# A change to a kernel

A Trainium2 kernel in Tile. Each change is traced through the code before it is run; then its result is given, and at the end why.

## The inputs

From the reference program:

~~~python
D_MODEL = 2048
BATCH = 1
SEQ = 256
DEPTH = 1
CHUNK = 64
GLA_HEADS = 4
GLA_DK = 128
GLA_DV = 256
GLA_QK = GLA_HEADS * GLA_DK
GLA_V = GLA_HEADS * GLA_DV
GLA_LORA = 16
GLA_TAU = 16.0
RWKV_HEADS = 16
RWKV_HD = 64
RWKV_W = RWKV_HEADS * RWKV_HD
DECAY_LORA = 96
AAA_LORA = 96
GATE_LORA = 256
GN_EPS = 64e-5
N_BRANCH = 2
D_FF = 5632
NORM_EPS = 1e-6
GLA_SPLITS = (GLA_QK, GLA_QK, GLA_V, GLA_V, GLA_LORA)
GLA_IN = 2 * GLA_QK + 2 * GLA_V + GLA_LORA
RWKV_SPLITS = (RWKV_W, RWKV_W, RWKV_W, DECAY_LORA, AAA_LORA, GATE_LORA)
RWKV_IN = 3 * RWKV_W + DECAY_LORA + AAA_LORA + GATE_LORA
D_IN = GLA_IN + RWKV_IN + N_BRANCH * D_MODEL
BRANCH_IN = GLA_V + RWKV_W
kernel_name = "hybrid_gla_rwkv7_macaron_block"
_first_inputs = setup_inputs
_narrow_inputs = setup_inputs
~~~

The reference program's inputs, by name, type and shape:

~~~text
x: float32 [1, 256, 2048]
ffn1_norm: float32 [1, 2048]
ffn1_wg: float32 [1, 2048, 5632]
ffn1_wu: float32 [1, 2048, 5632]
ffn1_wd: float32 [1, 5632, 2048]
mix_norm: float32 [1, 2048]
w_in: float32 [1, 2048, 10704]
gla_w_a2: float32 [1, 16, 512]
gla_b_a: float32 [1, 512]
gla_gn_w: float32 [1, 256]
rwkv_mu: float32 [1, 3520]
rwkv_w0: float32 [1, 1024]
rwkv_w_w2: float32 [1, 96, 1024]
rwkv_a0: float32 [1, 1024]
rwkv_w_a2: float32 [1, 96, 1024]
rwkv_w_g2: float32 [1, 256, 1024]
rwkv_k_k: float32 [1, 1024]
rwkv_k_a: float32 [1, 1024]
rwkv_r_k: float32 [1, 16, 64]
rwkv_lnx_w: float32 [1, 1024]
rwkv_lnx_b: float32 [1, 1024]
gate_b: float32 [1, 4096]
w_branch: float32 [1, 2048, 2048]
w_out: float32 [1, 2048, 2048]
ffn2_norm: float32 [1, 2048]
ffn2_wg: float32 [1, 2048, 5632]
ffn2_wu: float32 [1, 2048, 5632]
ffn2_wd: float32 [1, 5632, 2048]
final_norm: float32 [2048]
~~~

## The kernel

This version passes the check below.

~~~python
import math
from contextlib import ExitStack, contextmanager
import numpy as np
import concourse.bacc as bacc
import concourse.bass as bass
import concourse.tile as tile
from concourse import mybir
from concourse._compat import with_exitstack
from concourse.bass_utils import run_bass_kernel_spmd
F32 = mybir.dt.float32
F32R = mybir.dt.float32r
U8 = mybir.dt.uint8
AF = mybir.ActivationFunctionType
ALU = mybir.AluOpType
AX = mybir.AxisListType
P = 128
SEQ = 256
D = 2048
D_FF = 5632
CH = 64
NB = 512
NT = SEQ // P
EPS = 1e-6
GN_EPS = 64e-5
DECAY = math.exp(-0.5)
Q_OFF, K_OFF, V_OFF, R_OFF, A_OFF = 0, 512, 1024, 2048, 3072
RR_OFF, RK_OFF, RV_OFF, LORA_OFF, GATE_OFF = 3088, 4112, 5136, 6160, 6608
C_ID, C_ME, C_MO, C_MI, C_EYE, C_BLK, C_SCAN, C_SEL = 0, 128, 192, 256, 320, 384, 512, 1024
C_MSK = 1026
C_N = C_MSK + 12 * 64
LEVELS = (1, 2, 4, 8, 16, 32)
R_F1, R_MIX, R_F2, R_W0, R_A0, R_KK, R_KA, R_RK = 0, 16, 32, 48, 56, 64, 72, 80
R_MUR, R_MUK, R_BA, R_MUW, R_MUA, R_MUG = 88, 96, 104, 108, 109, 110
R_N = 112
def constants():
    c = np.zeros((P, C_N), np.float32)
    i = np.arange(P)
    s = i % CH
    t = np.arange(CH)
    c[:, C_ID:C_ID + P] = np.eye(P)
    strict = (s[:, None] < t[None, :]).astype(np.float32)
    low = (i < CH)[:, None]
    c[:, C_ME:C_ME + CH] = np.where(low, -strict, strict)
    c[:, C_MO:C_MO + CH] = np.where(low, strict, -strict)
    c[:, C_MI:C_MI + CH] = s[:, None] <= t[None, :]
    c[:, C_EYE:C_EYE + CH] = s[:, None] == t[None, :]
    c[:, C_BLK:C_BLK + P] = (i[:, None] // CH) == (i[None, :] // CH)
    c[:, C_SCAN:C_SCAN + 512] = (np.arange(512) % CH != 0)[None, :]
    c[:, C_SEL:C_SEL + 2] = (i[:, None] // CH) == np.arange(2)[None, :]
    for n, w in enumerate(LEVELS):
        same = (s[:, None] // (2 * w)) == (t[None, :] // (2 * w))
        row = same & ((s[:, None] // w) % 2 == 1) & ((t[None, :] // w) % 2 == 0)
        col = same & ((s[:, None] // w) % 2 == 0) & ((t[None, :] // w) % 2 == 1)
        c[:, C_MSK + 2 * n * CH:C_MSK + (2 * n + 1) * CH] = row
        c[:, C_MSK + (2 * n + 1) * CH:C_MSK + (2 * n + 2) * CH] = col
    return c
@with_exitstack
def block_kernel(ctx, tc, A, out, dbg=None):
    nc = tc.nc
    PSUM, DRAM = bass.MemoryType.PSUM, bass.MemoryType.DRAM
    const = ctx.enter_context(tc.tile_pool(name="const", bufs=1))
    actp = ctx.enter_context(tc.tile_pool(name="actp", bufs=1))
    small = ctx.enter_context(tc.tile_pool(name="small", bufs=4))
    tiny = ctx.enter_context(tc.tile_pool(name="tiny", bufs=4))
    dram = ctx.enter_context(tc.tile_pool(name="dram", bufs=1, space=DRAM))
    pmm = ctx.enter_context(tc.tile_pool(name="pmm", bufs=4, space=PSUM))
    psm = ctx.enter_context(tc.tile_pool(name="psm", bufs=4, space=PSUM))
    cnt = [0]
    def nm(s):
        cnt[0] += 1
        return f"{s}_{cnt[0]}"
    def mk(pool, shape, tag, dtype=F32, bufs=None):
        return pool.tile(shape, dtype, tag=tag, name=nm(tag), bufs=bufs)
    def h2(shape):
        return mk(small, shape, "h2")
    def tn(shape, tag, bufs=2):
        return mk(tiny, shape, tag, bufs=bufs)
    def pst(shape):
        return mk(psm, shape, "ps")
    def tap(name, ap):
        if dbg and name in dbg:
            nc.sync.dma_start(dbg[name], ap)
    @contextmanager
    def phase(name):
        with tc.tile_pool(name=name, bufs=1, reuse_waits="tile") as pool:
            yield pool
    def mm(*args, **kw):
        tc.keep_in_program_order(nc.tensor.matmul(*args, **kw))
    def tr(*args):
        tc.keep_in_program_order(nc.tensor.transpose(*args))
    now, side = [0.0], []
    def later(gen, delay=0.0):
        side.append([now[0] + delay, len(side), gen])
    def step(task):
        wait = next(task[2], None)
        if wait is None:
            side.remove(task)
        else:
            task[0] = max(task[0], now[0] - 3.0) + wait
    def tick(us):
        now[0] += us
        for task in sorted(side, key=lambda a: a[0]):
            if task[0] <= now[0]:
                step(task)
    def drain(until=None):
        while side and not (until and until()):
            step(min(side, key=lambda a: a[0]))
    cst = const.tile([P, C_MSK], F32, name="cst")
    msk = const.tile([P, 2 * len(LEVELS), CH], U8, name="msk")
    vec = const.tile([P, R_N], F32, name="vec")
    nc.sync.dma_start(cst[:, 0:P], A["c_f32"][:, 0:P])
    ident = cst[:, C_ID:C_ID + P]
    eye = cst[:, C_EYE:C_EYE + CH]
    blk = cst[:, C_BLK:C_BLK + P]
    scanm = cst[:, C_SCAN:C_SCAN + 512]
    mu = A["rwkv_mu"][0]
    vec1 = const.tile([P, 16], F32, name="vec1")
    def first_vector(row1):
        nc.scalar.dma_start(row1, A["ffn1_norm"][0].rearrange("(r c) -> r c", c=P))
        pv = pst([P, 16])
        tr(pv, row1, ident[0:16, 0:16])
        nc.vector.tensor_copy(vec1, pv)
    def vectors(rows):
        nc.gpsimd.memset(rows, 0.0)
        for r0, src in (
            (R_MIX, A["mix_norm"][0]),
            (R_F2, A["ffn2_norm"][0]),
            (R_W0, A["rwkv_w0"][0]),
            (R_A0, A["rwkv_a0"][0]),
            (R_KK, A["rwkv_k_k"][0]),
            (R_KA, A["rwkv_k_a"][0]),
            (R_RK, A["rwkv_r_k"][0].rearrange("h d -> (h d)")),
            (R_MUR, mu[0:1024]),
            (R_MUK, mu[1024:2048]),
            (R_BA, A["gla_b_a"][0]),
            (R_MUG, mu[3264:3520]),
        ):
            v = src.rearrange("(r c) -> r c", c=P)
            nc.gpsimd.dma_start(rows[r0:r0 + v.shape[0], :], v)
        nc.gpsimd.dma_start(rows[R_MUW:R_MUW + 2, 0:96], mu[3072:3264].rearrange("(r c) -> r c", c=96))
        yield 60.0
        pv = pst([P, P])
        tr(pv[:, 0:R_N], rows[0:R_N, :], ident[0:R_N, 0:R_N])
        nc.vector.tensor_copy(vec, pv[:, 0:R_N])
    def col(r, n=P):
        if r < R_MIX:
            return vec1[0:n, r:r + 1]
        return vec[0:n, r:r + 1]
    wts = ctx.enter_context(tc.tile_pool(name="wts", bufs=3))
    loads = []
    def wtiles():
        return mk(wts, [P, 2, NB], "hi", F32R), mk(wts, [P, 2, NB], "lo", F32R)
    def wload(parts, width, tiles=wtiles):
        raw = mk(wts, [P, 4, NB], "raw")
        pieces = 2 if loads else 1
        for src, off, n in parts:
            for k in range(0, 4, 4 // pieces):
                k1 = k + 4 // pieces
                nc.sync.dma_start(raw[:, k:k1, off:off + n], src[k * P:k1 * P].rearrange("(k p) n -> p k n", p=P))
        if loads:
            loads.pop(0)()
        res = []
        for h in range(2):
            hi, lo = tiles()
            src = raw[:, 2 * h:2 * h + 2, 0:width]
            with tc.high_priority():
                nc.scalar.copy(hi[:, :, 0:width], src)
                nc.vector.tensor_sub(lo[:, :, 0:width], src, hi.bitcast(F32)[:, :, 0:width])
            for k in range(2):
                res.append((hi[:, k, 0:width], lo[:, k, 0:width]))
        return res
    def linear(xhl, nk, wsrc, width=NB, ps=None, kgs=None):
        ps = ps or [mk(pmm, [P, NB], "pm") for _ in range(NT)]
        for kg in kgs or range(nk // 4):
            for j, (hi, lo) in enumerate(wload(wsrc(kg * 4 * P), width)):
                kt = 4 * kg + j
                for t in range(NT):
                    xh, xl = xhl(kt, t)
                    o = ps[t][:, 0:width]
                    mm(o, xh, hi, start=kt == 0, stop=False)
                    mm(o, xh, lo, start=False, stop=False)
                    mm(o, xl, hi, start=False, stop=kt == nk - 1)
                tick(6 * width / 2400)
        return ps
    def linear_by_rows(xhl, nk, wsrc, spare, evacuate):
        ws = []
        tiles = (wtiles() if i < 3 else spare() for i in range(nk // 2))
        for t in range(NT):
            ps = mk(pmm, [P, NB], "pm")
            for kt in range(nk):
                if kt == len(ws):
                    ws += wload(wsrc(kt * P), NB, lambda: next(tiles))
                hi, lo = ws[kt]
                xh, xl = xhl(kt, t)
                mm(ps, xh, hi, start=kt == 0, stop=False)
                mm(ps, xh, lo, start=False, stop=False)
                mm(ps, xl, hi, start=False, stop=kt == nk - 1)
            evacuate(t, ps)
    def cols(w, c0, n=NB):
        return lambda r0: [(w[r0:r0 + 4 * P, c0:c0 + n], 0, n)]
    def rsqrt(dst, ss, scale, eps):
        v = tn(list(ss.shape), "rsv")
        h = tn(list(ss.shape), "rsh")
        nc.vector.tensor_scalar(v, ss, scale, eps, ALU.mult, ALU.add)
        nc.gpsimd.memset(h, -0.5)
        nc.gpsimd.tensor_tensor(dst, v, h, ALU.pow)
    def split(hi, lo, src):
        nc.scalar.copy(hi, src)
        nc.vector.tensor_sub(lo, src, hi.bitcast(F32))
    class Normed:
        def __init__(self, x, g0):
            self.x, self.g0, self.done = x, g0, 0
            self.part = tn([P, NT, 4], "part")
            self.rinv = tn([P, NT], "rinv")
            if g0 is not None:
                self.xh = mk(actp, [P, D // P, SEQ], "xh", F32R)
                self.xl = mk(actp, [P, D // P, SEQ], "xl", F32R)
        def stats(self, c, t0=0, t1=NT):
            for t in range(t0, t1):
                sq = h2([P, NB])
                nc.scalar.activation(sq, self.x[:, t, c * NB:(c + 1) * NB], AF.Square,
                                     accum_out=self.part[:, t, c:c + 1])
            if c == 3:
                ss = tn([P, t1 - t0], "ss")
                nc.vector.tensor_reduce(ss, self.part[:, t0:t1], AX.X, ALU.add)
                rsqrt(self.rinv[:, t0:t1], ss, 1.0 / D, EPS)
        def block(self, c):
            x, xh, xl = self.x, self.xh, self.xl
            for kt in range(4 * c, 4 * c + 4, 2):
                yield 1.0
                ps = pst([P, 2, SEQ])
                for j in range(2):
                    for t in range(NT):
                        tr(ps[:, j, t * P:(t + 1) * P], x[:, t, (kt + j) * P:(kt + j + 1) * P], ident)
                for j in range(2):
                    g = col(self.g0 + kt + j)
                    nc.scalar.activation(xh[:, kt + j, :], ps[:, j, :], AF.Copy, scale=g)
                    nc.vector.scalar_tensor_tensor(
                        xl[:, kt + j, :], ps[:, j, :], g, xh.bitcast(F32)[:, kt + j, :], ALU.mult, ALU.subtract)
            self.stats(c)
            self.done += 1
        def __call__(self, kt, t):
            drain(lambda: self.done > kt // 4)
            return self.xh[:, kt, t * P:(t + 1) * P], self.xl[:, kt, t * P:(t + 1) * P]
    def transposed(srcs, hi, lo):
        for t in range(NT):
            yield 2.0
            ps = pst([P, 4, P])
            for j in range(4):
                tr(ps[:, j, :], srcs[t][:, j * P:(j + 1) * P], ident)
            split(hi[:, :, t * P:(t + 1) * P], lo[:, :, t * P:(t + 1) * P], ps)
    def of(tiles):
        def get(kt, t):
            drain(lambda: len(tiles) > kt // 4)
            hi, lo = tiles[kt // 4]
            return hi[:, kt % 4, t * P:(t + 1) * P], lo[:, kt % 4, t * P:(t + 1) * P]
        return get
    def ffn(pool, x, xT, wg, wu, wd, then, by_rows=None):
        for b0, nb in ((0, 4), (4, 4), (8, 3)):
            hid = []
            def hidden(hs):
                hi, lo = mk(pool, [P, 4, SEQ], "hid", F32R, 12), mk(pool, [P, 4, SEQ], "hid", F32R, 12)
                yield from transposed(hs, hi, lo)
                hid.append((hi, lo))
            for b in range(b0, b0 + nb):
                pg = linear(xT, 16, cols(wg, b * NB))
                pu = linear(xT, 16, cols(wu, b * NB))
                hs = []
                for t in range(NT):
                    s = h2([P, NB])
                    nc.scalar.activation(s, pg[t], AF.Silu, scale=xT.rinv[:, t:t + 1])
                    nc.vector.scalar_tensor_tensor(s, pu[t], xT.rinv[:, t:t + 1], s, ALU.mult, ALU.mult)
                    hs.append(s)
                later(hidden(hs))
            xhl = of(hid)
            for c in range(D // NB):
                w = cols(wd[b0 * NB:(b0 + nb) * NB], c * NB)
                if by_rows and b0 == 8 and c == 3:
                    def evacuate(t, ps):
                        xs = x[:, t, 3 * NB:]
                        nc.vector.scalar_tensor_tensor(xs, ps, 0.5, xs, ALU.mult, ALU.add)
                        by_rows(t)
                    def spare():
                        return [mk(pool, [P, 4, SEQ], "hid", F32R, 12).rearrange("p (k a) n -> p k (a n)", k=2) for _ in range(2)]
                    linear_by_rows(xhl, 4 * nb, w, spare, evacuate)
                    break
                pd = linear(xhl, 4 * nb, w)
                for t in range(NT):
                    xs = x[:, t, c * NB:(c + 1) * NB]
                    nc.vector.scalar_tensor_tensor(xs, pd[t], 0.5, xs, ALU.mult, ALU.add)
                if b0 == 8:
                    then(c)
    xd = dram.tile([P, NT, D], F32, name="xd")
    with phase("f1") as f1:
        x = mk(f1, [P, NT, D], "x")
        def xload(c):
            cs = slice(c * NB, (c + 1) * NB)
            for t in range(NT):
                nc.sync.dma_start(x[:, t, cs], A["x"][0, t * P:(t + 1) * P, cs])
        xload(0)
        loads.extend(lambda c=c: xload(c) for c in range(1, 4))
        first_vector(mk(f1, [16, P], "row1"))
        later(vectors(mk(f1, [P, P], "rows")))
        n1 = Normed(x, R_F1)
        for c in range(4):
            later(n1.block(c), 5.0 * c - 3.0)
        n2 = []
        def to_mixer(c):
            if not n2:
                n2.append(Normed(x, R_MIX))
            later(n2[0].block(c), 1.5)
        ffn(f1, x, n1, A["ffn1_wg"][0], A["ffn1_wu"][0], A["ffn1_wd"][0], to_mixer)
        nc.sync.dma_start(cst[:, P:C_MSK], A["c_f32"][:, P:C_MSK])
        mf = mk(f1, [P, 2 * len(LEVELS), CH], "hid", F32, 12)
        nc.gpsimd.dma_start(mf.rearrange("p a b -> p (a b)"), A["c_f32"][:, C_MSK:C_N])
        nc.vector.tensor_copy(msk, mf)
        tap("x1", x)
        nc.gpsimd.dma_start(xd, x)
        xT = n2[0]
        rinv = xT.rinv
        w_in = A["w_in"][0]
        def lora_cols(r0):
            return [(w_in[r0:r0 + 4 * P, A_OFF:A_OFF + 16], 0, 16),
                    (w_in[r0:r0 + 4 * P, LORA_OFF:LORA_OFF + 448], 16, 448)]
        lora_ps = linear(xT, 16, lora_cols, 464)
    mixer = ExitStack()
    mg = mixer.enter_context(phase("mg"))
    def ot():
        return mk(mg, [P, 4, SEQ], "ot", F32R, 6)
    def rowscaled(ps, width=NB):
        res = []
        for t in range(NT):
            s = h2([P, NB])
            nc.scalar.activation(s[:, 0:width], ps[t][:, 0:width], AF.Copy, scale=rinv[:, t:t + 1])
            res.append(s)
        return res
    def chan_major(dsts, srcs, scale=1.0):
        for t in range(NT):
            yield 2.0
            ps = pst([P, 4, P])
            for j in range(4):
                tr(ps[:, j, :], srcs[t][:, j * P:(j + 1) * P], ident)
            j = 0
            for d in dsts:
                n = d.shape[1]
                nc.scalar.mul(d[:, :, t * P:(t + 1) * P], ps[:, j:j + n, :], scale)
                j += n
    def shifted(d, p, m, n=P):
        nc.vector.tensor_sub(d[0:n, 1:SEQ], p[0:n, 0:SEQ - 1], p[0:n, 1:SEQ])
        nc.vector.tensor_scalar(d[0:n, 0:1], p[0:n, 0:1], -1.0, None, ALU.mult)
        nc.vector.scalar_tensor_tensor(p[0:n], d[0:n], m, p[0:n], ALU.mult, ALU.add)
    lora = const.tile([P, 4, SEQ], F32, name="lora")
    gla_a = tn([16, SEQ], "gla_a", 1)
    w_lo, a_lo, g_lo = lora[0:96, 0, :], lora[0:96, 1, :], lora[:, 2:4, :]
    def low_rank(tok):
        for t in range(NT):
            yield 2.0
            ps = pst([P, 4, P])
            psa = pst([P, P])
            tr(ps[0:96, 0, :], tok[t][:, 16:112], ident)
            tr(ps[0:96, 1, :], tok[t][:, 112:208], ident)
            tr(ps[:, 2, :], tok[t][:, 208:336], ident)
            tr(ps[:, 3, :], tok[t][:, 336:464], ident)
            tr(psa[0:16, :], tok[t][:, 0:16], ident)
            ts = slice(t * P, (t + 1) * P)
            nc.scalar.copy(lora[0:96, 0:2, ts], ps[0:96, 0:2, :])
            nc.scalar.copy(lora[:, 2:4, ts], ps[:, 2:4, :])
            nc.scalar.copy(gla_a[:, ts], psa[0:16, :])
        for j, (r, n) in enumerate(((R_MUW, 96), (R_MUA, 96), (R_MUG, P), (R_MUG + 1, P))):
            shifted(h2([P, SEQ]), lora[:, j, :], col(r, n), n)
        nc.scalar.activation(w_lo, w_lo, AF.Tanh)
        nc.scalar.activation(g_lo, g_lo, AF.Sigmoid)
        tap("lora", lora)
    later(low_rank(rowscaled(lora_ps, 464)))
    oglaT = []
    gpx = ExitStack()
    gp = gpx.enter_context(phase("gla"))
    def g1(shape, tag, bufs=1):
        return mk(gp, shape, tag, F32, bufs)
    gk, gq, kdec = g1([P, 4, SEQ], "gk"), g1([P, 4, SEQ], "gq"), g1([P, NT, 4, P], "kdec")
    la, mn = g1([P, 4, SEQ], "la"), g1([P, 4, SEQ], "mn")
    et, gss, gri = g1([P, 16], "et"), g1([P, 8], "gss"), g1([P, 8], "gri")
    wa2, gnw = g1([16, 512], "wa2"), g1([P, 256], "gnw")
    nc.gpsimd.dma_start(wa2, A["gla_w_a2"][0])
    nc.gpsimd.dma_start(gnw, A["gla_gn_w"][0].partition_broadcast(P))
    gv, gr, og = [], [], []
    def gla_keys(tok):
        yield from chan_major([gk], tok)
        for hp in range(2):
            yield 1.0
            ps = pst([P, 2, SEQ])
            for j in range(2):
                h = 2 * hp + j
                mm(ps[:, j, :], wa2[:, h * P:(h + 1) * P], gla_a, start=True, stop=True)
            for j in range(2):
                h = 2 * hp + j
                b = col(R_BA + h)
                nc.scalar.activation(la[:, h, :], ps[:, j, :], AF.Abs, bias=b)
                nc.vector.tensor_scalar(mn[:, h, :], ps[:, j, :], b, 0.0, ALU.add, ALU.min)
        nc.scalar.activation(la, la, AF.Exp, scale=-1.0)
        nc.vector.tensor_scalar(la, la, 1.0, None, ALU.add)
        nc.scalar.activation(la, la, AF.Ln)
        nc.vector.tensor_sub(mn, mn, la)
        for hp in range(2):
            hs = slice(2 * hp, 2 * hp + 2)
            nc.vector.tensor_tensor_scan(la[:, hs, :].rearrange("p h t -> p (h t)"), scanm,
                                         mn[:, hs, :].rearrange("p h t -> p (h t)"), 0.0, ALU.mult, ALU.add)
        cum4 = la.rearrange("p h (c s) -> p (h c) s", s=CH)
        nc.scalar.activation(et, cum4[:, :, CH - 1], AF.Exp, scale=1.0 / 16)
        mn4 = mn.rearrange("p h (c s) -> p (h c) s", s=CH)
        nc.vector.tensor_sub(mn4, cum4[:, :, CH - 1:CH].to_broadcast([P, 16, CH]), cum4)
        nc.scalar.activation(mn, mn, AF.Exp, scale=1.0 / 16)
        nc.vector.tensor_mul(gk, gk, mn)
        yield 18.0
        for t in range(NT):
            ps = pst([P, 4, P])
            for h in range(4):
                tr(ps[:, h, :], gk[:, h, t * P:(t + 1) * P], ident)
            nc.scalar.copy(kdec[:, t], ps)
            yield 1.0
    def gla_out():
        og.extend(g1([P, NT, NB], "og", 2) for _ in range(2))
        state = None
        for c in range(4):
            t, r0 = c // 2, (c % 2) * CH
            new = g1([P, 4, 256], "gst", 2)
            for hp in range(2):
                yield 1.0
                ps = pst([P, 2, 256])
                for j in range(2):
                    h = 2 * hp + j
                    mm(ps[:, j, :], kdec[r0:r0 + CH, t, h, :], gv[hp][r0:r0 + CH, t, j * 256:(j + 1) * 256],
                       start=True, stop=True)
                if state is None:
                    nc.scalar.copy(new[:, 2 * hp:2 * hp + 2, :], ps)
                else:
                    for j in range(2):
                        h = 2 * hp + j
                        nc.vector.scalar_tensor_tensor(new[:, h, :], state[:, h, :], et[:, 4 * h + c:4 * h + c + 1],
                                                       ps[:, j, :], ALU.mult, ALU.add)
            state = new
            yield 1.0
            for hp in range(2):
                yield 1.0
                ps = pst([P, 2, 256])
                for j in range(2):
                    h = 2 * hp + j
                    mm(ps[r0:r0 + CH, j, :], gq[:, h, c * CH:(c + 1) * CH], state[:, h, :], start=True, stop=True)
                nc.vector.tensor_copy(og[hp][r0:r0 + CH, t, :].rearrange("p (j v) -> p j v", j=2), ps[r0:r0 + CH])
        tap("gla_o0", og[0])
        each = [(hp, t, j, 4 * hp + 2 * t + j, slice(j * 256, (j + 1) * 256))
                for hp in range(2) for t in range(NT) for j in range(2)]
        for hp, t, j, i, cs in each:
            nc.scalar.activation(h2([P, 256]), og[hp][:, t, cs], AF.Square, accum_out=gss[:, i:i + 1])
        rsqrt(gri, gss, 1.0 / 256, EPS)
        for hp, t, j, i, cs in each:
            nc.vector.scalar_tensor_tensor(og[hp][:, t, cs], og[hp][:, t, cs], gri[:, i:i + 1], gnw, ALU.mult, ALU.mult)
        yield 4.0
        for hp in range(2):
            while len(gr) <= hp:
                yield 1.0
            nc.vector.tensor_mul(og[hp], og[hp], gr[hp])
            yield 6.0
            hi, lo = ot(), ot()
            yield from transposed([og[hp][:, t, :] for t in range(NT)], hi, lo)
            oglaT.append((hi, lo))
        tap("gla_T0", oglaT[0][0].bitcast(F32))
    later(gla_keys(rowscaled(linear(xT, 16, cols(w_in, K_OFF)))))
    later(chan_major([gq], rowscaled(linear(xT, 16, cols(w_in, Q_OFF))), 128 ** -0.5))
    for res, off, func in ((gv, V_OFF, AF.Copy), (gr, R_OFF, AF.Silu)):
        for i in range(2):
            ps = linear(xT, 16, cols(w_in, off + i * NB))
            v = g1([P, NT, NB], "gvr", 4)
            for t in range(NT):
                nc.scalar.activation(v[:, t, :], ps[t], func, scale=rinv[:, t:t + 1])
            res.append(v)
        if res is gv:
            later(gla_out(), 2.0)
    rk_ps = linear(xT, 16, cols(w_in, RK_OFF))
    drain()
    E, O = slice(0, CH), slice(CH, P)
    ROWS = (E, O)
    orwT = []
    def c4(a):
        return a.rearrange("p (c s) -> p c s", s=CH)
    def bc(a, n=4):
        return a.unsqueeze(1).to_broadcast([a.shape[0], n, a.shape[1]])
    def rt(shape, tag, bufs=2, dtype=F32):
        return mk(rw, shape, tag, dtype, bufs)
    half = []
    def rwkv_in(hh, ps=None):
        rk = [rt([P, 2, SEQ], "rkr", 6) for _ in range(2)]
        later(chan_major(rk, rowscaled(ps or linear(xT, 16, cols(w_in, RK_OFF + hh * NB)))))
        rr = [rt([P, 2, SEQ], "rkr", 6) for _ in range(2)]
        later(chan_major(rr, rowscaled(linear(xT, 16, cols(w_in, RR_OFF + hh * NB)))))
        ps = linear(xT, 16, cols(w_in, RV_OFF + hh * NB))
        rv, vp = rt([P, NT, NB], "rv"), [rt([P, NB], "vp", 2) for _ in range(NT)]
        for t in range(NT):
            nc.scalar.activation(rv[:, t, :], ps[t], AF.Copy, scale=rinv[:, t:t + 1])
        nc.vector.memset(vp[0][0:1, :], 0.0)
        for t in range(NT):
            nc.gpsimd.dma_start(vp[t][1:P, :], rv[0:P - 1, t, :])
        nc.gpsimd.dma_start(vp[1][0:1, :], rv[P - 1:P, 0, :])
        muv = rt([P, NB], "muv", 1)
        nc.gpsimd.dma_start(muv, mu[2048 + hh * NB:2048 + (hh + 1) * NB].partition_broadcast(P))
        for t in range(NT):
            nc.vector.tensor_sub(vp[t], vp[t], rv[:, t, :])
            nc.vector.tensor_mul(vp[t], vp[t], muv)
        for t in range(NT):
            nc.vector.tensor_add(rv[:, t, :], rv[:, t, :], vp[t])
        tap(f"rv{hh}", rv)
        half.append((rk, rr, rv, ot(), ot()))
    def lane(first):
        for p in range(first, 8, 2):
            while len(half) <= p // 4:
                yield 1.0
            rk, rr, rv, hi, lo = half[p // 4]
            pl = p % 4
            yield from pair(p // 4, pl, rk[pl // 2][:, pl % 2, :], rr[pl // 2][:, pl % 2, :], rv, hi, lo)
            finished.append(p)
            if all(i in finished for i in range(4 * (p // 4), 4 * (p // 4) + 4)):
                orwT.append((hi, lo))
    finished = []
    W = 1.9
    def pair(hh, pl, rk, rr, rv, hi, lo):
        p = 4 * hh + pl
        ch = slice(p * P, (p + 1) * P)
        ww, wa, wg2 = rt([96, P], "ww"), rt([96, P], "wa"), rt([P, 2, P], "wg2")
        nc.gpsimd.dma_start(ww, A["rwkv_w_w2"][0][:, ch])
        nc.gpsimd.dma_start(wa, A["rwkv_w_a2"][0][:, ch])
        nc.gpsimd.dma_start(wg2, A["rwkv_w_g2"][0][:, ch].rearrange("(k p) n -> p k n", p=P))
        lns = []
        for name in ("rwkv_lnx_w", "rwkv_lnx_b"):
            ln = rt([P, CH], name)
            v = A[name][0][ch].rearrange("(e d) -> e d", d=CH)
            for e in range(2):
                nc.gpsimd.dma_start(ln[ROWS[1 - e]], v[e, :].partition_broadcast(CH))
            lns.append(ln)
        def et_(tag):
            return rt([P, SEQ], tag, 1)
        shifted(rt([P, SEQ], "sh", 1), rk, col(R_MUK + p))
        shifted(rt([P, SEQ], "sh", 1), rr, col(R_MUR + p))
        kk, rn = et_("kk"), et_("rn")
        nc.vector.tensor_scalar(kk, rk, col(R_KK + p), None, ALU.mult)
        nc.scalar.activation(rn, kk, AF.Square)
        yield 2 * W
        ps = pst([P, 2, SEQ])
        mm(ps[:, 0, :], ww, w_lo, start=True, stop=True)
        mm(ps[:, 1, :], wa, a_lo, start=True, stop=True)
        psn = pst([P, 2, SEQ])
        mm(psn[:, 0, :], blk, rn, start=True, stop=True)
        for k in range(2):
            mm(psn[:, 1, :], wg2[:, k, :], g_lo[:, k, :], start=k == 0, stop=k == 1)
        pt, at, pi = et_("pt"), et_("at"), et_("pi")
        nc.scalar.activation(pt, ps[:, 0, :], AF.Sigmoid, bias=col(R_W0 + p))
        nc.scalar.activation(at, ps[:, 1, :], AF.Sigmoid, bias=col(R_A0 + p))
        nc.vector.tensor_scalar(rn, psn[:, 0, :], 1e-24, None, ALU.max)
        nc.scalar.activation(rn, rn, AF.Sqrt)
        gt = rt([P, SEQ], "gt")
        nc.scalar.copy(gt, psn[:, 1, :])
        nc.vector.tensor_tensor_scan(pi, scanm[:, 0:SEQ], pt, 0.0, ALU.mult, ALU.add)
        nc.vector.reciprocal(rn, rn)
        nc.scalar.activation(pt, pi, AF.Exp, scale=-DECAY)
        nc.scalar.activation(pi, pi, AF.Exp, scale=DECAY)
        pc = rt([P, 4], "pc")
        nc.vector.tensor_copy(pc, c4(pt)[:, :, CH - 1])
        nc.vector.tensor_mul(kk, kk, rn)
        up = rt([P, SEQ], "sh", 1)
        nc.vector.tensor_scalar(up, at, -1.0, col(R_KA + p), ALU.add, ALU.mult)
        nc.vector.scalar_tensor_tensor(rk, up, 1.0, rk, ALU.add, ALU.mult)
        nc.vector.tensor_mul(at, at, kk)
        nc.vector.scalar_tensor_tensor(rn, rr, col(R_RK + p), rk, ALU.mult, ALU.mult)
        tap(f"kk{p}", kk)
        tap(f"km{p}", rk)
        tap(f"pt{p}", pt)
        kr = rt([P, 4, 2, CH], "kr")
        bk = rt([P, 4, 2, CH], "bk")
        for e, r in enumerate(ROWS):
            nc.vector.tensor_mul(kr[r, :, 1 - e, :], c4(rr)[r], c4(pt)[r])
            nc.vector.tensor_mul(kr[r, :, e, 1:CH], c4(kk)[r, :, 1:CH], c4(pt)[r, :, 0:CH - 1])
            nc.vector.tensor_copy(kr[r, :, e, 0:1], c4(kk)[r, :, 0:1])
            nc.vector.tensor_mul(bk[r, :, e, :], c4(at)[r], c4(pi)[r])
            nc.vector.tensor_mul(bk[r, :, 1 - e, :], c4(rk)[r], c4(pi)[r])
        uv = rt([P, 2, 4, CH], "uv")
        for e in range(2):
            for par in range(2):
                src = rv[par * CH:(par + 1) * CH, :, pl * P + e * CH:pl * P + (e + 1) * CH]
                nc.gpsimd.dma_start(uv[ROWS[1 - e], e, :, :].rearrange("s (t r) d -> s t r d", r=2)[:, :, par, :], src)
        yield 14.5
        def quads(ps, lhs, rhs):
            for c in range(4):
                for e, r in enumerate(ROWS):
                    mm(ps[r, c, :], lhs(e, r, c), rhs(e, r, c), start=True, stop=True)
        def own(a):
            return lambda e, r, c: a[r, c, :]
        ak = rt([P, 2, 4, CH], "ak")
        lt = rt([P, 2, 4, P], "lt")
        for e, r in enumerate(ROWS):
            ps = pst([P, 4, P])
            for c in range(4):
                mm(ps[:, c, :], bk[r, c].rearrange("p a s -> p (a s)"),
                                 kr[r, c].rearrange("p a s -> p (a s)"), start=True, stop=True)
            m = (C_ME, C_MO)[e]
            ck, cr = e * CH, (1 - e) * CH
            nc.vector.tensor_mul(ak[:, e], ps[:, :, ck:ck + CH], bc(cst[:, m:m + CH]))
            nc.vector.tensor_mul(lt[:, e, :, cr:cr + CH], ps[:, :, cr:cr + CH], bc(cst[:, C_MI:C_MI + CH]))
        yield W / 2
        for e, r in enumerate(ROWS):
            ps = pst([P, 4, CH])
            for c in range(4):
                tr(ps[:, c, :], bk[r, c].rearrange("p a s -> p (a s)"), ident[r, r])
            nc.scalar.copy(lt[:, e, :, e * CH:(e + 1) * CH], ps)
        psb = pst([P, 4])
        for c in range(4):
            cs = slice(c * CH, (c + 1) * CH)
            for e, r in enumerate(ROWS):
                mm(psb[ROWS[1 - e], c:c + 1], rn[r, cs], cst[r, C_SEL + e:C_SEL + e + 1], start=True, stop=True)
        bon = rt([P, 4], "bon")
        nc.vector.tensor_copy(bon, psb)
        tap(f"bon{p}", bon)
        yield W
        wp = rt([P, 4, CH], "wp")
        ps = pst([P, 4, CH])
        quads(ps, lambda e, r, c: kr[r, c, e, :], lambda e, r, c: ident[r, r])
        nc.scalar.copy(wp, ps)
        ps = pst([P, 4, CH])
        quads(ps, lambda e, r, c: ak[ROWS[1 - e], e, c, :], lambda e, r, c: uv[ROWS[1 - e], e, c, :])
        for e, r in enumerate(ROWS):
            nc.scalar.mul(uv[r, e], ps[r], -1.0)
        xx, xt = rt([P, 4, CH], "xx"), rt([P, 4, CH], "xt")
        def lvl(n, tr, r=slice(0, P)):
            return bc(msk[r, 2 * n + tr, :])
        def nt(e, r, c):
            return ak[r, e, c, :]
        flat = "p c s -> p (c s)"
        nc.vector.tensor_copy(xt, bc(eye))
        for e, r in enumerate(ROWS):
            nc.vector.copy_predicated(xt[r], lvl(0, 1, r), ak[r, e])
        nc.vector.transpose(xx.rearrange(flat), xt.rearrange(flat))
        for n in range(1, len(LEVELS)):
            ps = pst([P, 4, CH])
            quads(ps, nt, own(xx))
            y1 = rt([P, 4, CH], "y1")
            nc.scalar.copy(y1, ps)
            yield W
            ps = pst([P, 4, CH])
            quads(ps, own(xt), own(y1))
            nc.vector.copy_predicated(xx, lvl(n, 0), ps)
            if n < len(LEVELS) - 1:
                nc.vector.transpose(xt.rearrange(flat), xx.rearrange(flat))
            yield W
        ps = pst([P, 4, P])
        quads(ps, own(xx), lambda e, r, c: lt[r, e, c, :])
        for e, r in enumerate(ROWS):
            nc.scalar.copy(lt[r, e], ps[r])
        yield W
        ps = pst([P, 4, P])
        quads(ps, own(wp), lambda e, r, c: lt[r, e, c, :])
        for e, r in enumerate(ROWS):
            nc.vector.tensor_sub(kr[r, :, e, :], bc(eye[r, :]), ps[r, :, e * CH:(e + 1) * CH])
            nc.vector.tensor_sub(kr[r, :, 1 - e, :], kr[r, :, 1 - e, :], ps[r, :, (1 - e) * CH:(2 - e) * CH])
        yl = rt([P, 4, CH], "yl")
        st = None
        for c in range(4):
            yield 2.6
            psf = [pst([P, CH]) for _ in range(2)]
            for e, r in enumerate(ROWS):
                mm(psf[e], lt[:, e, c, :], uv[:, e, c, :], start=True, stop=c == 0)
                if c:
                    mm(psf[e], kr[r, c].rearrange("p a s -> p (a s)"), st[r, :], start=False, stop=True)
            if c < 3:
                new = rt([P, CH], "st")
                for e, r in enumerate(ROWS):
                    nc.vector.tensor_scalar(new[r], psf[e][r], pc[r, c:c + 1], None, ALU.mult)
                st = new
            for e in range(2):
                o = ROWS[1 - e]
                nc.scalar.copy(yl[o, c, :], psf[e][o])
        tap(f"y{p}", yl)
        s1, s2, rs = rt([P, 4], "s1"), rt([P, 4], "s2"), rt([P, 4], "rs")
        sq = rt([P, 4, CH], "sq", 1)
        nc.vector.tensor_reduce(s1, yl, AX.X, ALU.add)
        nc.vector.tensor_scalar(s1, s1, 1.0 / CH, None, ALU.mult)
        nc.vector.tensor_sub(yl, yl, s1.unsqueeze(2).to_broadcast([P, 4, CH]))
        nc.scalar.activation(sq, yl, AF.Square)
        nc.vector.tensor_reduce(s2, sq, AX.X, ALU.add)
        rsqrt(rs, s2, 1.0 / CH, GN_EPS)
        nc.vector.tensor_mul(yl, yl, rs.unsqueeze(2).to_broadcast([P, 4, CH]))
        nc.vector.tensor_mul(yl, yl, bc(lns[0]))
        nc.vector.tensor_add(yl, yl, bc(lns[1]))
        for e in range(2):
            o = ROWS[1 - e]
            nc.vector.tensor_mul(sq[o], uv[o, e], bon[o].unsqueeze(2).to_broadcast([CH, 4, CH]))
        nc.vector.tensor_add(yl, yl, sq)
        yield 9.0
        ps = pst([P, SEQ])
        for c in range(4):
            for e, r in enumerate(ROWS):
                o = ROWS[1 - e]
                mm(ps[r, c * CH:(c + 1) * CH], yl[o, c, :], ident[o, o], start=True, stop=True)
        nc.vector.tensor_mul(gt, gt, ps)
        split(hi[:, pl, :], lo[:, pl, :], gt)
        tap(f"orw{p}", gt)
    gpx.close()
    rwx = ExitStack()
    rw = rwx.enter_context(phase("rw"))
    rwkv_in(0, rk_ps)
    later(lane(0))
    later(lane(1), 30.0)
    rwkv_in(1)
    wb = A["w_branch"][0]
    gb = A["gate_b"][0]
    md = dram.tile([6, P, NT, NB], F32, name="md")
    def gate(c0):
        ps = linear(xT, 16, cols(w_in, GATE_OFF + c0))
        b = mk(mg, [P, NB], "gb", F32, 1)
        nc.sync.dma_start(b, gb[c0:c0 + NB].partition_broadcast(P))
        s = mk(mg, [P, NT, NB], "mg", F32, 2)
        for t in range(NT):
            nc.vector.scalar_tensor_tensor(s[:, t, :], ps[t], rinv[:, t:t + 1], b, ALU.mult, ALU.add)
        nc.scalar.activation(s, s, AF.Sigmoid)
        return s
    xg, xr = of(oglaT), of(orwT)
    for j in range(4):
        s = gate(j * NB)
        ps = linear(xg, 8, cols(wb, j * NB))
        for t in range(NT):
            nc.vector.tensor_mul(s[:, t, :], s[:, t, :], ps[t])
        nc.gpsimd.dma_start(md[j], s)
    for j in range(2, 4):
        nc.gpsimd.dma_start(md[2 + j], gate(D + j * NB))
    sig2 = [gate(D + j * NB) for j in range(2)]
    def removals(j, ps, kg):
        return linear(xr, 8, cols(wb[1024:2048], j * NB), ps=ps, kgs=[kg])
    started = [removals(j, None, 0) for j in range(2)]
    drain()
    rwx.close()
    mt = mixer.enter_context(phase("mt"))
    merged = []
    def merge(j, ps):
        m = mk(mt, [P, NT, NB], "mr", F32, 2)
        nc.gpsimd.dma_start(m, md[j])
        if j < 2:
            s = sig2[j]
        else:
            s = mk(mt, [P, NT, NB], "sg", F32, 2)
            nc.gpsimd.dma_start(s, md[2 + j])
        ps = removals(j, ps or removals(j, None, 0), 1)
        for t in range(NT):
            nc.vector.tensor_mul(s[:, t, :], s[:, t, :], ps[t])
        nc.vector.tensor_add(s, s, m)
        def split_up():
            hi, lo = mk(mt, [P, 4, SEQ], "mt", F32R, 8), mk(mt, [P, 4, SEQ], "mt", F32R, 8)
            yield from transposed([s[:, t, :] for t in range(NT)], hi, lo)
            merged.append((hi, lo))
        later(split_up(), 1.5)
    for j in range(4):
        merge(j, started[j] if j < 2 else None)
    xp = ctx.enter_context(tc.tile_pool(name="xp", bufs=1, side="right", reuse_waits="tile"))
    x = mk(xp, [P, NT, D], "x2")
    nc.gpsimd.dma_start(x, xd)
    xm = of(merged)
    n3 = None
    for c in range(D // NB):
        ps = linear(xm, 16, cols(A["w_out"][0], c * NB))
        for t in range(NT):
            xs = x[:, t, c * NB:(c + 1) * NB]
            nc.vector.tensor_add(xs, xs, ps[t])
        n3 = n3 or Normed(x, R_F2)
        later(n3.block(c), 1.5)
    tap("x2", x)
    mixer.close()
    with phase("f2") as f2:
        n4 = Normed(x, None)
        fn = mk(f2, [P, D], "fn")
        nc.gpsimd.dma_start(fn, A["final_norm"].partition_broadcast(P))
        def final(c):
            n4.stats(c)
            for t in range(NT):
                xs = x[:, t, c * NB:(c + 1) * NB]
                nc.vector.tensor_mul(xs, xs, fn[:, c * NB:(c + 1) * NB])
        def rows_done(t):
            xs = x[:, t, 3 * NB:]
            n4.stats(3, t, t + 1)
            nc.vector.tensor_mul(xs, xs, fn[:, 3 * NB:])
            r = n4.rinv[:, t:t + 1]
            for c0, n in ((0, 640), (1280, 768), (640, 640)):
                cs = slice(c0, c0 + n)
                if c0 == 1280:
                    nc.scalar.activation(x[:, t, cs], x[:, t, cs], AF.Copy, scale=r)
                else:
                    nc.vector.tensor_scalar(x[:, t, cs], x[:, t, cs], r, None, ALU.mult)
                nc.sync.dma_start(out[0, t * P:(t + 1) * P, cs], x[:, t, cs])
        ffn(f2, x, n3, A["ffn2_wg"][0], A["ffn2_wu"][0], A["ffn2_wd"][0], final, rows_done)
def kernel(**inputs):
    nc = bacc.Bacc("TRN2", target_bir_lowering=False, num_devices=1)
    arrays, args = {}, {}
    given = dict(inputs, c_f32=constants())
    for name, a in given.items():
        a = np.ascontiguousarray(a)
        arrays[f"in_{name}_dram"] = a
        args[name] = nc.dram_tensor(f"in_{name}_dram", a.shape, mybir.dt.from_np(a.dtype), kind="ExternalInput").ap()
    out = nc.dram_tensor("out_0_dram", (1, SEQ, D), F32, kind="ExternalOutput").ap()
    with tile.TileContext(nc, schedule_with_timeline_sim=True) as tc:
        block_kernel(tc, args, out)
    r = run_bass_kernel_spmd(nc, [arrays], core_ids=[0])
    return r.results[0]["out_0_dram"]
~~~

## The check

Each version is built for the chip and then run in the instruction-level simulator with its race detector on. The run must end, and the outputs must be finite and agree with the reference within bounds. A version can fail by a data race, a semaphore race, a deadlock, NaN or inf, wrong values, a read of memory that it has not written, or a refusal by the build. The simulator fills memory that was never written with NaN and refuses most reads of bytes that still belong to an earlier tile. Tile gives a tile its slot at its first write; tiles of one tag take their slots in the order in which the code first writes them, while other ready work may be reordered; a deadlock over slots is found when the kernel is built.

## Change 1, to the kernel above

~~~diff
--- before.py
+++ after.py
@@ -108,15 +108,21 @@
     cst = const.tile([P, C_MSK], F32, name="cst")
     msk = const.tile([P, 2 * len(LEVELS), CH], U8, name="msk")
     vec = const.tile([P, R_N], F32, name="vec")
-    nc.sync.dma_start(cst[:, 0:P], A["c_f32"][:, 0:P])
+    nc.scalar.dma_start(cst[:, 0:P], A["c_f32"][:, 0:P])
     ident = cst[:, C_ID:C_ID + P]
     eye = cst[:, C_EYE:C_EYE + CH]
     blk = cst[:, C_BLK:C_BLK + P]
     scanm = cst[:, C_SCAN:C_SCAN + 512]
     mu = A["rwkv_mu"][0]
     vec1 = const.tile([P, 16], F32, name="vec1")
+    idle = []
+    def warm_up(n):
+        ps = pst([P, NB])
+        for _ in range(n):
+            mm(ps, idle[0][:, 0:P], idle[0], start=True, stop=True)
     def first_vector(row1):
         nc.scalar.dma_start(row1, A["ffn1_norm"][0].rearrange("(r c) -> r c", c=P))
+        warm_up(5)
         pv = pst([P, 16])
         tr(pv, row1, ident[0:16, 0:16])
         nc.vector.tensor_copy(vec1, pv)
@@ -152,20 +158,23 @@
         return mk(wts, [P, 2, NB], "hi", F32R), mk(wts, [P, 2, NB], "lo", F32R)
     def wload(parts, width, tiles=wtiles):
         raw = mk(wts, [P, 4, NB], "raw")
-        pieces = 2 if loads else 1
+        pieces = 4 if loads else 1
         for src, off, n in parts:
             for k in range(0, 4, 4 // pieces):
                 k1 = k + 4 // pieces
                 nc.sync.dma_start(raw[:, k:k1, off:off + n], src[k * P:k1 * P].rearrange("(k p) n -> p k n", p=P))
-        if loads:
-            loads.pop(0)()
+                if loads and k % 2:
+                    loads.pop(0)()
+                if len(loads) == 5 and k == 3:
+                    loads.pop(0)()
         res = []
         for h in range(2):
             hi, lo = tiles()
-            src = raw[:, 2 * h:2 * h + 2, 0:width]
-            with tc.high_priority():
-                nc.scalar.copy(hi[:, :, 0:width], src)
-                nc.vector.tensor_sub(lo[:, :, 0:width], src, hi.bitcast(F32)[:, :, 0:width])
+            for k0, k1 in ((0, 1), (1, 2)) if pieces == 4 else ((0, 2),):
+                src = raw[:, 2 * h + k0:2 * h + k1, 0:width]
+                with tc.high_priority():
+                    nc.scalar.copy(hi[:, k0:k1, 0:width], src)
+                    nc.vector.tensor_sub(lo[:, k0:k1, 0:width], src, hi.bitcast(F32)[:, k0:k1, 0:width])
             for k in range(2):
                 res.append((hi[:, k, 0:width], lo[:, k, 0:width]))
         return res
@@ -204,12 +213,21 @@
         nc.vector.tensor_scalar(v, ss, scale, eps, ALU.mult, ALU.add)
         nc.gpsimd.memset(h, -0.5)
         nc.gpsimd.tensor_tensor(dst, v, h, ALU.pow)
+    def rsqrt_near(dst, ss, scale, eps):
+        v, r, u = (tn(list(ss.shape), t) for t in ("nv", "nr", "nu"))
+        nc.vector.tensor_scalar(v, ss, scale, eps, ALU.mult, ALU.add)
+        nc.scalar.activation(u, v, AF.Sqrt)
+        nc.vector.reciprocal(r, u)
+        nc.vector.tensor_mul(u, r, v)
+        nc.vector.tensor_mul(u, u, r)
+        nc.vector.tensor_scalar(u, u, -0.5, 1.5, ALU.mult, ALU.add)
+        nc.vector.tensor_mul(dst, r, u)
     def split(hi, lo, src):
         nc.scalar.copy(hi, src)
         nc.vector.tensor_sub(lo, src, hi.bitcast(F32))
     class Normed:
-        def __init__(self, x, g0):
-            self.x, self.g0, self.done = x, g0, 0
+        def __init__(self, x, g0, first=False):
+            self.x, self.g0, self.done, self.first = x, g0, 0, first
             self.part = tn([P, NT, 4], "part")
             self.rinv = tn([P, NT], "rinv")
             if g0 is not None:
@@ -223,7 +241,8 @@
             if c == 3:
                 ss = tn([P, t1 - t0], "ss")
                 nc.vector.tensor_reduce(ss, self.part[:, t0:t1], AX.X, ALU.add)
-                rsqrt(self.rinv[:, t0:t1], ss, 1.0 / D, EPS)
+                root = rsqrt if self.g0 is not None else rsqrt_near
+                root(self.rinv[:, t0:t1], ss, 1.0 / D, EPS)
         def block(self, c):
             x, xh, xl = self.x, self.xh, self.xl
             for kt in range(4 * c, 4 * c + 4, 2):
@@ -237,10 +256,12 @@
                     nc.scalar.activation(xh[:, kt + j, :], ps[:, j, :], AF.Copy, scale=g)
                     nc.vector.scalar_tensor_tensor(
                         xl[:, kt + j, :], ps[:, j, :], g, xh.bitcast(F32)[:, kt + j, :], ALU.mult, ALU.subtract)
+                if kt == 0 and self.first:
+                    warm_up(2)
+                self.done += 0.5
             self.stats(c)
-            self.done += 1
         def __call__(self, kt, t):
-            drain(lambda: self.done > kt // 4)
+            drain(lambda: self.done > kt // 2 / 2)
             return self.xh[:, kt, t * P:(t + 1) * P], self.xl[:, kt, t * P:(t + 1) * P]
     def transposed(srcs, hi, lo):
         for t in range(NT):
@@ -293,15 +314,17 @@
     xd = dram.tile([P, NT, D], F32, name="xd")
     with phase("f1") as f1:
         x = mk(f1, [P, NT, D], "x")
+        idle.append(mk(f1, [P, NB], "idle", mybir.dt.bfloat16))
+        nc.vector.memset(idle[0], 0.0)
         def xload(c):
-            cs = slice(c * NB, (c + 1) * NB)
+            cs = slice(2 * c * P, 2 * (c + 1) * P)
             for t in range(NT):
                 nc.sync.dma_start(x[:, t, cs], A["x"][0, t * P:(t + 1) * P, cs])
         xload(0)
-        loads.extend(lambda c=c: xload(c) for c in range(1, 4))
+        loads.extend(lambda c=c: xload(c) for c in range(1, 8))
         first_vector(mk(f1, [16, P], "row1"))
         later(vectors(mk(f1, [P, P], "rows")))
-        n1 = Normed(x, R_F1)
+        n1 = Normed(x, R_F1, True)
         for c in range(4):
             later(n1.block(c), 5.0 * c - 3.0)
         n2 = []
@@ -782,15 +805,16 @@
         def rows_done(t):
             xs = x[:, t, 3 * NB:]
             n4.stats(3, t, t + 1)
-            nc.vector.tensor_mul(xs, xs, fn[:, 3 * NB:])
             r = n4.rinv[:, t:t + 1]
-            for c0, n in ((0, 640), (1280, 768), (640, 640)):
+            nc.vector.scalar_tensor_tensor(xs, xs, r, fn[:, 3 * NB:], ALU.mult, ALU.mult)
+            for c0, n in ((0, 704), (1536, 512), (704, 832)):
                 cs = slice(c0, c0 + n)
-                if c0 == 1280:
+                if c0 == 0:
                     nc.scalar.activation(x[:, t, cs], x[:, t, cs], AF.Copy, scale=r)
-                else:
+                elif c0 == 704:
                     nc.vector.tensor_scalar(x[:, t, cs], x[:, t, cs], r, None, ALU.mult)
-                nc.sync.dma_start(out[0, t * P:(t + 1) * P, cs], x[:, t, cs])
+                q = nc.scalar if c0 == 0 else nc.sync
+                q.dma_start(out[0, t * P:(t + 1) * P, cs], x[:, t, cs])
         ffn(f2, x, n3, A["ffn2_wg"][0], A["ffn2_wu"][0], A["ffn2_wd"][0], final, rows_done)
 def kernel(**inputs):
     nc = bacc.Bacc("TRN2", target_bir_lowering=False, num_devices=1)
~~~

### Trace

1. The hunks, in order.
 - `cst[:, 0:P]` is loaded from the scalar queue. New list `idle` and `warm_up(n)`, which takes one `ps` slot (`psm`, 4 slots of one bank) and runs n matmuls. `first_vector` calls `warm_up(5)`.
 - `wload`: `pieces` 4 while `loads` is not empty, new pop rules, and hi/lo made per k slice (0,1),(1,2).
 - New `rsqrt_near`, tags `nv`, `nr`, `nu` in `tiny`.
 - `Normed`: flag `first`, choice of root, `done` in halves, threshold `kt // 2 / 2`, `warm_up(2)` in the first block.
 - `f1`: tile `idle` bf16 [128,512] with a memset; `xload` covers 256 columns, 8 chunks.
 - `rows_done`: multiply fused with r; column pieces 704, 512, 832; two DMA queues.

2. Is `idle` written before its first read? `idle.append(...)` and `nc.vector.memset(idle[0], 0.0)` precede `first_vector(...)`, whose `warm_up(5)` reads it. The lhsT is [128,128] bf16 and the rhs [128,512] bf16; the output is [128,512] fp32, exactly 2 KiB, one bank. The Trainium skill's PSUM page allows one bank per matmul. The matmuls have `start=True, stop=True` in a bank that only this tile uses, so they clear no bits of an open group. The result is never read, so no zero reaches an output.

3. Can `ps` slots jam? First tiles: #1 warm-up, #2 `pv`, #3 block 0 kt 0, #4 warm-up(2), #5 block 0 kt 2. #5 waits only for the matmuls of #1, earlier on TensorE. #6 waits for the `vec1` copy out of `pv`, which needs only a transpose already issued. No cycle.

4. Do all x loads precede their readers in the trace? `xload(0)` writes 0:256, then `loads` holds c=1..7 (7 entries).
 - wload 1: at k=1 a pop gives xload(1) (6 left); at k=3 a pop gives xload(2) (5 left), then `len(loads) == 5 and k == 3` pops xload(3) (4 left). Columns 0:1024 are written.
 - wload 2: xload(4), xload(5). wload 3: xload(6), xload(7), 0 left. wload 4: `pieces` is 1.

5. Readers, with 1.28 µs per tick. Tasks: blocks at -3, 2, 7, 12; vectors at 0. At kt=0, after wload 1, `drain` steps block 0 twice: it yields, then transposes columns 0:256, and `done` is 0.5 > 0. Tick to 1.28: block 0 does 256:512 and `stats(0)` over 0:512, both written. Block 1 yields at 2.56, does 512:768 at 3.84, and does 768:1024 at 5.12. At that point only wload 1 has been traced, so chunk 3 is needed, and the special pop supplied it. This is the tightest place and it holds.

6. Middle and end: block 2 yields at 7.68, reads 1024:1280 at 8.96 and 1280:1536 at 10.24, after wload 2. Block 3 yields at 12.8, reads 1536:1792 at 14.08 and 1792:2048 at 15.36, after wload 3 (kt=8 begins at 10.24). Every read follows its write.

7. Could half counts be credited to the wrong block? That needs block c+1's first half before block c's second. In n1 each block finishes before the next starts (step 5). For n2 and n3, `later(...block(c), 1.5)` follows a linear each time, and the next linear has 12 or 16 ticks, while a block takes 3 steps with waits of 1.0. `drain` picks the smallest time, so the older block goes first. Order stands.

8. `done` now rises before `stats`. Might `rinv` be read unwritten? With kt=14 the code after `self.done += 0.5` leaves the loop and runs `self.stats(c)` with no yield, and `drain` tests only after a step. The threshold for kt 14 and 15 is 3.5, so block 3's last step, stats included, is traced before `xT.rinv` is read. The last n2 block is also forced inside `f1`, by `lora_ps`.

9. wload halves: for h=1 and (1,2), the source is `raw[:, 3:4]` and the destination `hi[:, 1:2]`. The union is both k slices of both tiles, as `res` uses. The raw DMA at k writes `raw[:, k:k+1]` from rows kP to (k+1)P. Tag order is unchanged: first writes still go h=0, then h=1. Width-1 middle dims are legal.

10. `cst` and `row1` now share the scalar queue. The DMA page says completion is not FIFO, but the transpose reading both carries Tile's waits on each, so no order of the queue is relied on.

11. Space: largest while `rw` is open. const 4128+768+448+64+4096 = 9504; actp 32768; small 8192; wts 49152; tiny formerly 64 (`part`) +64 (`rinv`) +64 (`ss`) +128 (`rsv`, `rsh`) +1024 (`gla_a`) = 1344, now +6*32 = 1536. Base 101152. mg: 24576+2048+8192 = 34816.
 rw: rkr 12288, rv 8192, vp 4096, muv 2048, ww and wa 2048, wg2 2048, ln 1024, sh 1024, five [P,SEQ] 5120, gt 2048, kr, bk, uv and ak 16384, lt 8192, wp 2048, xx and xt 4096, y1 2048, yl 2048, st 512, sq 1024, and pc, bon, s1, s2, rs 320: 76608.
 Total 212576 against about 208 KiB, the usable size the SBUF page gives: a few hundred bytes left. `idle` (1 KiB) lives only in `f1`, whose extra is about 66 KiB, far below. It fits, narrowly.

12. `rsqrt_near`: v = ss/D + eps; u = sqrt(v); r = 1/u; u = r·v·r; u = 1.5 - 0.5u; dst = r·u. That is a Newton step for v^-0.5, so it corrects the Sqrt table error. All operands are [128,1] in SBUF from partition 0, two slots per tag for t=0 and 1. v is at least 1e-6, so nothing becomes inf. The callers with `g0` set keep the pow form.

13. `rows_done`: `final(0..2)` multiplied columns 0:1536 by `fn`, unscaled. Columns 1536:2048 now get x·r·fn in one instruction, after `stats(3)` has read them. Pieces: 0:704 scaled on ScalarE, 1536:2048 not scaled again (neither branch matches), 704:1536 scaled on VectorE. 704+832 = 1536, so the row is covered once and scaled once. Each DMA follows the writer of its columns, with Tile's dependency, and output regions are disjoint across the two queues.

14. Weighing: no fault was reached. The riskiest access is block 1's read of columns 768:1024 at 5.12 µs, closed by `if len(loads) == 5 and k == 3`. The remaining doubt is the narrow space margin. The forecast is a pass.

Verdict before the run: it passes the check (chance of passing: 90 in 100).

### Result

The version passed the check. It also gave the right result on a Trainium2 chip.

## Why change 1 passed

A near version read memory that it had not written, or went out of bounds:

~~~text
RuntimeError: Attempt to read data for sbuf tensor x_1_87 (id: 10) accessed memory that's partially uninitialized
~~~

From that version to this one:

~~~diff
--- before.py
+++ after.py
@@ -165,4 +165,6 @@
                 nc.sync.dma_start(raw[:, k:k1, off:off + n], src[k * P:k1 * P].rearrange("(k p) n -> p k n", p=P))
                 if loads and k % 2:
+                    loads.pop(0)()
+                if len(loads) == 5 and k == 3:
                     loads.pop(0)()
         res = []
~~~

The weak point is the trace order of the loads of `x` against the blocks that transpose it. Rule, from the code: a read takes only what writes traced before it have put there. `xload(c)` now covers 256 columns, and `loads` starts with 7 entries.

The first `wload` pops chunk 1 at k=1 and chunk 2 at k=3, leaving 5. The line `if len(loads) == 5 and k == 3` then pops chunk 3, so columns 0:1024 are written. The next `wload` comes after four ticks of 1.28. Within them block 1 yields at 2.56, transposes 512:768 at 3.84 and 768:1024 at 5.12. Blocks 2 and 3 finish at 10.24 and 15.36, just before the third and fourth `wload`; chunks 4, 5 and then 6, 7 are traced by then.

The near version lacks that `if` and its pop. Columns 768:1024 are then unwritten when block 1 takes its second half and `stats(1)` reads 512:1024, which is the likely read behind "sbuf tensor x_1_87 ... partially uninitialized"; the message names the tensor, not the instruction. Every later chunk would also come one place late: block 2 would lack chunk 5 at 10.24 and block 3 chunk 7 at 15.36. Those later reads were not run separately.

The trace in hindsight. The forecast was right. Steps 4 and 5 decided it: 7 entries, three pops in the first `wload`, and block 1's read of 768:1024 at 5.12. Step 14 named the very line whose absence broke the near version. The space sum in step 11 recounts to 101152 + 34816 + 76608 = 212576 bytes, under about 208 KiB; since the build accepted the version, that doubt is settled. Step 9's "Width-1 middle dims are legal" was asserted without a closing line, and the accepted build settles it too.

To carry over. When loads are cut into smaller chunks and issued from a countdown list inside another loader, replay the pops against the simulated clock of the readers, and check that each reader's columns are traced as written before its step, especially at the last tick before the next pop.
